# A change to a kernel

A Trainium2 kernel in raw Bass. Each change is traced through the code before it is run; then its result is given, and at the end why.

## The inputs

From the reference program:

~~~python
D_MODEL = 1024
BATCH = 1
SEQ = 256
DEPTH = 2
GRID_W = 64
CTX_LEN = 256
N_MIXERS = 2
HEAD_SIZE = 64
N_HEADS = D_MODEL // HEAD_SIZE
DECAY_LORA = 64
ICLR_LORA = 64
VRES_LORA = 32
GATE_LORA = 128
GN_EPS = 64e-5
N_DIR = 2
CHUNK = 128
SG_GROUPS = 16
SG_FFN = 4 * D_MODEL
SG_HALF = SG_FFN // 2
N_EXPERTS = 16
N_EXPERT_GROUPS = 4
TOP_K = 2
EXPERT_FFN = 512
N_MOD = 6
NORM_EPS = 1e-6
LN_EPS = 1e-5
kernel_name = "hybrid_rwkv7_chunksgu_groupmoe_prefix"
~~~

The reference program's inputs, by name, type and shape:

~~~text
x: float32 [1, 256, 1024]
c: float32 [1, 1024]
ctx: float32 [1, 256, 1024]
c_ctx: float32 [1024]
w_mod: float32 [2, 1024, 6144]
b_mod: float32 [2, 6144]
norm1_g: float32 [2, 1024]
norm2_g: float32 [2, 1024]
rw_mu: float32 [1, 6, 1024]
rw_wr: float32 [1, 1024, 1024]
rw_wk: float32 [1, 1024, 1024]
rw_wv: float32 [1, 1024, 1024]
rw_wo: float32 [1, 1024, 1024]
rw_w0: float32 [1, 2, 1024]
rw_w1: float32 [1, 2, 1024, 64]
rw_w2: float32 [1, 2, 64, 1024]
rw_a0: float32 [1, 2, 1024]
rw_a1: float32 [1, 2, 1024, 64]
rw_a2: float32 [1, 2, 64, 1024]
rw_v0: float32 [0, 1024]
rw_v1: float32 [0, 1024, 32]
rw_v2: float32 [0, 32, 1024]
rw_g1: float32 [1, 1024, 128]
rw_g2: float32 [1, 128, 1024]
rw_kk: float32 [1, 1024]
rw_ka: float32 [1, 1024]
rw_rk: float32 [1, 16, 64]
rw_lnx_g: float32 [1, 1024]
rw_lnx_b: float32 [1, 1024]
sg_w_in: float32 [1, 1024, 4096]
sg_b_in: float32 [1, 4096]
sg_ln_g: float32 [1, 2048]
sg_ln_b: float32 [1, 2048]
sg_w_s: float32 [1, 16, 128, 128]
sg_b_s: float32 [1, 16, 128]
sg_w_out: float32 [1, 2048, 1024]
w_router: float32 [1024, 16]
router_bias: float32 [16]
ex_w_gate: float32 [2, 16, 1024, 512]
ex_w_up: float32 [2, 16, 1024, 512]
ex_w_down: float32 [2, 16, 512, 1024]
final_g: float32 [1024]
~~~

## The kernel

This version passes the check below. Parts that the changes do not touch are left out, as marked.

~~~python
import concourse.bass as bass
from concourse import mybir
from contextlib import ExitStack
from math import exp
F32 = mybir.dt.float32
ACT = mybir.ActivationFunctionType
ALU = mybir.AluOpType
AX = mybir.AxisListType
P = 128
D = 1024
KT = D // P
T = 256
NT = T // P
HEADS, HS = 16, 64
# ... lines 15 to 17 left out
HALF = 2048
VG = HALF // P
# ... lines 20 to 22 left out
UNIT = 4096
RING = 6
DECAY = exp(-0.5)
LEVELS = [2, 4, 8, 16, 32, 64]
def bc(ap, dim, shape):
    return ap.unsqueeze(dim).broadcast_to(shape)
def build(nc, A, out):
    ctx = ExitStack()
    with ctx:
        def sem(name):
            return ctx.enter_context(nc.semaphore(name))
        ARENA = 53184
        arena = ctx.enter_context(nc.sbuf_tensor("arena", [P, ARENA], F32))
        psum = ctx.enter_context(nc.psum_tensor("psum", [P, 8 * 512], F32))
        def bank(i):
            return psum[:, 512 * i:512 * i + 512]
        class Place:
            def __init__(self, at):
                self.at = at
            def __call__(self, *dims):
# ... lines 43 to 45 left out
                ap = arena[:, self.at:self.at + n]
                self.at += n
                assert self.at <= ARENA, self.at
# ... lines 49 to 51 left out
                    ap = ap.rearrange("p (a b c) -> p a b c", b=dims[1], c=dims[2])
                return ap
        keep = Place(0)
        ident = keep(P)
        ones = keep(P)
# ... lines 57 to 63 stand in the diff
        before = keep(P)
        iota = keep(P)
        wr = keep(KT, EXPERTS)
        rbias = keep(EXPERTS)
        route = keep(512)
        plan = keep(2, 9).bitcast(mybir.dt.int32)
        KEEP_END = keep.at
        c_cols, ctx_cols = cols[:, 0, 0:8], cols[:, 0, 8:16]
# ... lines 72 to 75 left out
        kk_cols, ka_cols, rk_cols = cols[:, 0, 80:88], cols[:, 0, 88:96], cols[:, 0, 96:104]
# ... lines 77 to 79 left out
        RING_AT = KEEP_END
        ring = [arena[:, RING_AT + UNIT * s:RING_AT + UNIT * (s + 1)] for s in range(RING)]
        rw = Place(KEEP_END)
        kT = rw(KT, 2 * T)
        kkT = rw(KT, 2 * T)
        hones = rw(P)
# ... lines 86 to 90 left out
        tanw = rw(2 * T)
        loa = rw(2 * T)
        sigg = rw(T)
        lora2 = rw(3, D)
        omka = rw(KT)
        rksel = rw(KT, 2)
        smid, send = rw(KT), rw(KT)
        lmid, lend = rw(KT), rw(KT)
        bonus = rw(NT, HEADS)
# ... lines 100 to 105 stand in the diff
        xx = pj(KT, 2 * T)
        xj = [pj(KT, 2 * T), pj(KT, 2 * T)]
        slots2 = [pj(UNIT), pj(UNIT)]
# ... lines 109 to 116 stand in the diff
        buf1, buf2 = ck(HEADS, P), ck(HEADS, P)
        X, XT, T1 = ck(HEADS, P), ck(HEADS, P), ck(HEADS, P)
        sig, icl, D0, D1, E2 = ck(KT, P), ck(KT, P), ck(KT, P), ck(KT, P), ck(KT, P)
        W, U, S = ck(D), ck(D), ck(KT, P)
        yo = Place(TEMP_AT)
# ... lines 122 to 124 left out
        mx = Place(RING_AT + RING * UNIT)
# ... lines 126 to 128 left out
        gm = Place(mx.at)
# ... lines 130 to 137 left out
        ye = mx(D)
        uT = gm(VG, T)
        vtok = gm(NT, HALF)
        wsT = mx(VG, P)
        brow = mx(3, HALF)
        bsrow = mx(VG * P)
# ... lines 144 to 161 stand in the diff
        pr_mm, pr_ev = sem("pairs_done"), sem("pairs_masked")
        w1_mm, w1_ev = sem("w1_done"), sem("w1_ready")
        y1_mm, y1_ev = sem("y1_done"), sem("y1_added")
        xt2_r, tp_mm, tp_ev = sem("xt2_ready"), sem("x_transpose"), sem("xt_ready")
        t1_mm, t1_ev, x_mm, x_ev = map(sem, ("merge_nx", "merge_nx_masked", "merge_xnx", "merge_x_ready"))
        w_mm, w_ev, u_mm, u_ev, y_mm, y_ev, s_mm, s_ev, s_mid = map(sem, (
            "w_state_done", "w_ready", "u_done", "u_ready", "y_done", "y_added", "state_done", "state_next", "state_mid"))
        wo_in, ln_in = sem("wo_in"), sem("lnx_in")
        g_mm, g_ev, var_r, sd_r, y_r, y_T, yg_r, o_mm, x_r = map(sem, (
            "gate_done", "gate_ready", "var_ready", "sd_ready", "y_normed", "y_transposed", "yg_ready", "mixer_out_done", "x_mixed"))
        lg_mm, sc_r, m_r, rank_mm, ht_mm, ht_r, plan_r, moe_x = map(sem, (
            "logits_done", "scores_ready", "choice_ready", "ranks_done", "h_tok_transposed", "h_tok_ready",
            "plan_ready", "x_after_moe"))
        class Pass:
            def __init__(self, name):
                (self.picked, self.turned, self.given, self.gathered, self.staged, self.gate, self.up, self.silu,
                 self.hidden, self.hidden_turned, self.hidden_ready, self.down, self.out, self.scattered) = (
                    sem(f"{name}_{x}") for x in (
# ... lines 180 to 182 left out
        more_in = [sem(f"moe{l}_more_weights") for l in range(2)]
        gm_in = sem("gmlp_rows_in")
        u_pj, u_gl, v_pj, v_add, v_gl, v_ln0, v_sd, v_ln, ws_tr, ws_ev, sp_mm, sp_ev, go_mm = map(sem, (
            "u_proj", "u_gelu", "v_proj", "v_biased", "v_gelu", "v_var", "v_sd", "v_normed", "ws_transposed", "ws_ready",
            "spatial_done", "spatial_gated", "gmlp_out"))
        f_T, f_ev, stored = sem("out_transposed"), sem("out_ready"), sem("out_stored")
        CONSTS = [0]
        U_MOD0, U_EX0, U_MOD1 = 0, 12, 60
        U_WIN, U_WS, U_WOUT, U_EX1 = 72, 80, 81, 85
        U_EX = [U_EX0, U_EX1]
        def landed(eng, n):
            eng.wait_ge(loaded[n % RING], 16 * (n // RING + 1))
# ... lines 195 to 202 left out
            eng.wait_ge(plan_r, 2 * (l + 1))
            return eng.value_load(plan[0:1, l, 0:1], min_val=0, max_val=MORE)
        block = ctx.enter_context(nc.Block())
        @block.sync
        def _(sp):
# ... lines 208 to 222 stand in the diff
                             A[w][0].rearrange("(k p) (h f) -> h p k f", p=P, f=512)[h]).then_inc(pslot[n % 2], 16)
                if n == 1:
                    sp.wait_ge(mod_done, 12)
                    for i, w in enumerate(("rw_w1", "rw_a1")):
                        for d in range(2):
                            sp.dma_start(lora1[:, i, :, 64 * d:64 * d + 64],
                                         A[w][0, d].rearrange("(k p) c -> p k c", p=P)).then_inc(lora1_in, 16)
                    sp.dma_start(lora1[:, 2, :, :], A["rw_g1"][0].rearrange("(k p) c -> p k c", p=P))\
                      .then_inc(lora1_in, 16)
                    for i, w in enumerate(("rw_w2", "rw_a2")):
                        for d in range(2):
                            sp.dma_start(lora2[64 * d:64 * d + 64, i, :], A[w][0, d]).then_inc(lora2_in, 16)
                    sp.dma_start(lora2[:, 2, :], A["rw_g2"][0]).then_inc(lora2_in, 16)
            sp.wait_ge(til_r, 8)
            for h in range(2):
                sp.dma_start(wo[h].rearrange("p (k f) -> p k f", f=512),
                             A["rw_wo"][0].rearrange("(k p) (h f) -> h p k f", p=P, f=512)[h]).then_inc(wo_in, 16)
            sp.wait_ge(y_ev, 4)
            sp.dma_start(lng, A["rw_lnx_g"][0].partition_broadcast(P)).then_inc(ln_in, 16)
            sp.dma_start(lnb, A["rw_lnx_b"][0].partition_broadcast(P)).then_inc(ln_in, 16)
            def experts(l):
                src = [A["ex_w_gate"][l].rearrange("(i e) (k p) f -> i e p k f", p=P, e=2),
                       A["ex_w_up"][l].rearrange("(i e) (k p) f -> i e p k f", p=P, e=2),
                       A["ex_w_down"][l].rearrange("(i e) (k p) f -> i e p k f", p=P, e=2)]
                used = (moe_s[l].gate, moe_s[l].up, moe_s[l].down)
                def fetch(j, e, i, done):
                    s = ring[(U_EX[l] + 2 * j + e) % RING]
                    sp.dma_start(s.rearrange("p (k f) -> p k f", f=src[j].shape[-1]), src[j][i, e]).then_inc(done, 16)
                for j in range(3):
                    for e in range(2):
                        n = U_EX[l] + 2 * j + e
                        if l == 1:
                            sp.wait_ge(*freed[n - RING])
                        fetch(j, e, 0, loaded[n % RING])
                with sp.Fori(1, PAIRS) as i:
                    for j in range(3):
                        sp.wait_ge(used[j], i)
                        for e in range(2):
                            fetch(j, e, i, loaded[(U_EX[l] + 2 * j + e) % RING])
# ... lines 262 to 278 left out
            for u in range(12):
                freed[U_MOD1 + u] = (mod_done, 12 + u + 1)
# ... lines 281 to 287 left out
            for u in range(12):
                if u < RING:
                    sp.wait_ge(freed[U_MOD1 + u - RING], n_more + PAIRS)
                else:
                    sp.wait_ge(*freed[U_MOD1 + u - RING])
                unit(U_MOD1 + u, A["w_mod"][1].rearrange("(k p) (u f) -> u p k f", p=P, f=512)[u])
            sp.dma_start(brow[:, 0, :], A["sg_b_in"][0, HALF:2 * HALF].partition_broadcast(P)).then_inc(gm_in, 16)
            sp.dma_start(brow[:, 1, :], A["sg_ln_g"][0].partition_broadcast(P)).then_inc(gm_in, 16)
            sp.dma_start(brow[:, 2, :], A["sg_ln_b"][0].partition_broadcast(P)).then_inc(gm_in, 16)
            sp.dma_start(bsrow[0:1, :], A["sg_b_s"][0].rearrange("(a g) i -> a (g i)", a=1)).then_inc(gm_in, 16)
            for u in range(8):
                sp.wait_ge(*freed[U_WIN + u - RING])
                unit(U_WIN + u, A["sg_w_in"][0].rearrange("(k p) (u f) -> u p k f", p=P, f=512)[u])
            sp.wait_ge(*freed[U_WS - RING])
            s = U_WS % RING
            sp.dma_start(ring[s][:, 0:VG * P].rearrange("p (g j) -> p g j", j=P),
                         A["sg_w_s"][0].rearrange("g i j -> i g j")).then_inc(loaded[s], 16)
            for u in range(4):
                sp.wait_ge(*freed[U_WOUT + u - RING])
                unit(U_WOUT + u, A["sg_w_out"][0].rearrange("(u k p) f -> u p k f", p=P, k=4)[u])
            experts(1)
            sp.wait_ge(f_ev, 2)
            sp.dma_start(out[0].rearrange("(t p) d -> p t d", p=P), tok_out).then_inc(stored, 16)
# ... lines 311 to 327 stand in the diff
            def make(ins):
                made[0] += 1
                ins.then_inc(cst, 1)
                pool.wait_ge(cst, made[0])
            make(pool.memset(ident, 0.0))
            make(pool.memset(ones, 1.0))
            for i, v in enumerate((1e-6, 64e-5, 1e-5)):
# ... lines 335 to 340 left out
            make(pool.affine_select(out=ident, in_=ident, compare_op=ALU.not_equal, fill=1.0, base=0,
# ... lines 342 to 344 left out
            CONSTS[0] = made[0]
            pool.wait_ge(mod_done, 12)
            make(pool.memset(hones, 0.0))
# ... lines 348 to 350 left out
            make(pool.memset(rksel, 0.0))
            for h in range(2):
                make(pool.memset(hones[64 * h:64 * h + 64, 64 * h:64 * h + 64], 1.0))
            for d, (step, cm) in enumerate(((1, -1), (-1, 1))):
# ... lines 355 to 359 left out
            for d in range(2):
                for i, m in enumerate([1] + LEVELS):
# ... lines 362 to 368 left out
                                        pattern=[[-2 * m, P // (2 * m)], [0, m]], channel_multiplier=1))
            for d, m, v in views:
                first = m if d == 0 else 0
                make(pool.affine_select(out=v, in_=v, compare_op=ALU.is_ge, fill=0.0, base=first + m - 1,
                                        pattern=[[2 * m, P // (2 * m)], [0, m]], channel_multiplier=-1))
# ... lines 374 to 402 stand in the diff
                    hf, t = (q - 8) // 4, (q - 8) % 4
                    ins = act.copy(V[:, t, 512 * hf:512 * hf + 512], src)
                elif q < 24:
                    ins = act.copy(rT[:, q - 16, :], src[:, 0:T])
                elif q == 24:
                    ins = act.activation(tanw, src, ACT.Tanh)
                elif q == 25:
                    ins = act.copy(loa, src)
# ... lines 411 to 418 stand in the diff
                for m in range(8):
                    act.wait_ge(z_mm, 4 * n + m // 4 + 1)
                    if m == 0 and n > 0:
                        act.wait_ge(bk_tok, 4 * handed_before(n))
# ... lines 423 to 430 left out
                act.activation(smid, lmid, ACT.Exp, scale=-DECAY).then_inc(e_r, 1)
                act.activation(send, lend, ACT.Exp, scale=-DECAY).then_inc(e_r, 1)
                act.wait_ge(d0_r, n + 1)
                act.activation(E2, D1, ACT.Exp, scale=DECAY).then_inc(e_r, 1)
                act.activation(D0, D0, ACT.Exp, scale=-DECAY).then_inc(e_r, 1)
                act.wait_ge(e_r, 5 * n + 3)
                act.activation(D1, D1, ACT.Exp, scale=-DECAY).then_inc(e_r, 1)
                if not last:
                    for j, dst in enumerate((Btok, Btok, Ktok, Ktok)):
                        act.wait_ge(bk_T, 4 * handed_before(n) + j + 1)
                        act.copy(dst[:, 512 * (j % 2):512 * (j % 2) + 512], bank(4 + j)).then_inc(bk_tok, 1)
                act.wait_ge(w1_mm, 2 * n + 2)
                act.copy(W, psum[:, 0:1024]).then_inc(w1_ev, 1)
                for i in range(6):
                    for g in range(4):
                        act.wait_ge(tp_mm, 24 * n + 4 * i + g + 1)
                        dst = X if i == 0 else XT
                        act.copy(dst[:, 4 * g:4 * g + 4, :], bank(2 * g).rearrange("p (a b) -> p a b", b=P)).then_inc(tp_ev, 1)
                act.wait_ge(u_mm, 2 * n + 2)
                act.copy(U, psum[:, 1024:2048]).then_inc(u_ev, 1)
            act.wait_ge(g_mm, 4)
            act.copy(gT, psum[:, 2048:4096].rearrange("p (k t) -> p k t", t=T)).then_inc(g_ev, 1)
            act.wait_ge(var_r, 1)
            act.activation(yr, yv, ACT.Sqrt).then_inc(sd_r, 1)
            def router(l):
                act.wait_ge(lg_mm, l + 1)
                act.activation(route[:, 0:32], bank(1)[:, 0:32], ACT.Sigmoid).then_inc(sc_r, 1)
                for b in range(4):
                    act.wait_ge(ht_mm, 4 * l + b + 1)
                    act.copy(h2tok[:, b // 2, 512 * (b % 2):512 * (b % 2) + 512], bank(4 + b)).then_inc(ht_r, 1)
            def pair(Q, q):
                act.wait_ge(Q.gathered, q + 1)
                act.copy(xs, psum[:, 2048:3072].rearrange("p (k t) -> p k t", t=P)).then_inc(Q.staged, 1)
                act.wait_ge(Q.gate, q + 1)
                act.activation(sg, bank(4), ACT.Silu).then_inc(Q.silu, 1)
                act.wait_ge(Q.hidden_turned, q + 1)
                act.copy(heT, bank(6).rearrange("p (k t) -> p k t", t=P)).then_inc(Q.hidden_ready, 1)
            def moe(l):
                Q = moe_s[l]
                for b in range(4):
                    act.wait_ge(Q.turned, b + 1)
                    act.copy(giveT[:, 2 * b:2 * b + 2, :], bank(4 + b).rearrange("p (a t) -> p a t", t=T)).then_inc(Q.given, 1)
# ... lines 473 to 475 left out
                with act.Fori(0, MORE) as i:
                    with act.If(n_more > i):
                        act.wait_ge(Q.turned, i + 5)
                        act.copy(giveT[:, 0, :], bank(4)[:, 0:T]).then_inc(Q.given, 1)
                        pair(Q, i + PAIRS)
            act.wait_ge(x_r, 1)
# ... lines 482 to 487 stand in the diff
                act.wait_ge(u_pj, m // 2 * 2 + 2)
                act.activation(uT[:, m, :], bank(m // 2)[:, T * (m % 2):T * (m % 2) + T], ACT.Gelu,
                               bias=bu_cols[:, m:m + 1]).then_inc(u_gl, 1)
            for q in range(8):
# ... lines 492 to 494 left out
            for b in range(4):
                act.wait_ge(ws_tr, b + 1)
                act.copy(wsT[:, 4 * b:4 * b + 4, :], bank(b).rearrange("p (a j) -> p a j", j=P)).then_inc(ws_ev, 1)
            act.wait_ge(v_ln0, 2)
            act.activation(rstd, mv[:, :, 1], ACT.Sqrt, bias=epsc[:, 2:3]).then_inc(v_sd, 1)
            act.wait_ge(x_r, 2)
            norm(4, xT, sq, rs)
# ... lines 502 to 504 left out
            norm(5, xT, sq, rs)
            for t in range(2):
                act.wait_ge(f_T, 2 * t + 2)
                act.copy(tok_out[:, t, :], psum[:, 1024 + 1024 * t:2048 + 1024 * t]).then_inc(f_ev, 1)
        @block.vector
        def _(dve):
            steps = [0]
            def link(ins):
                steps[0] += 1
                ins.then_inc(dst, 1)
                dve.wait_ge(dst, steps[0])
            def send_step(ins):
# ... lines 517 to 523 stand in the diff
                m = modc[:, l, :, :]
                todo = [(0, m[:, 8:16, 1], n1_cols[0]), (1, m[:, 8:16, 0], n1_cols[0]), (2, m[:, 32:40, 0], n2_cols[0])] if l == 0 \
                    else [(3, m[:, 8:16, 0], n1_cols[1]), (4, m[:, 32:40, 0], n2_cols[1])]
                for i, sc, g in todo:
# ... lines 528 to 537 stand in the diff
                    else:
                        ins = dve.tensor_scalar(dest[:, k, :], dest[:, k, :], scale[:, k:k + 1], shift[:, k:k + 1], ALU.mult, ALU.add)
                    if k < KT - 1:
# ... lines 541 to 549 stand in the diff
                                       (Hh, KT, slice(0, T - 1), slice(1, T), slice(T - 1, T))):
                send_step(dve.tensor_tensor(xx[:, a:b, to], H[:, a:b, fr], H[:, a:b, to], ALU.subtract))
                send_step(dve.tensor_scalar(xx[:, a:b, edge], H[:, a:b, edge], -1.0, None, ALU.mult))
            for qd in range(4):
                for k in range(2 * qd, 2 * qd + 2):
                    hl, xl = H[:, k, T:2 * T], xx[:, k, T:2 * T]
                    if qd < 2:
                        g = lambda v: v.rearrange("p (r c) -> p r c", c=GRID_W)
                        to, fr = (slice(1, GRID_W), slice(0, GRID_W - 1))[::1 if qd == 0 else -1]
                        edge = slice(0, 1) if qd == 0 else slice(GRID_W - 1, GRID_W)
                        send_step(dve.tensor_tensor(g(xl)[:, :, to], g(hl)[:, :, fr], g(hl)[:, :, to], ALU.subtract))
                        send_step(dve.tensor_scalar(g(xl)[:, :, edge], g(hl)[:, :, edge], -1.0, None, ALU.mult))
                    else:
                        to, fr = (slice(GRID_W, T), slice(0, T - GRID_W))[::1 if qd == 2 else -1]
                        edge = slice(0, GRID_W) if qd == 2 else slice(T - GRID_W, T)
# ... lines 565 to 572 stand in the diff
                for k in range(KT):
# ... lines 574 to 597 stand in the diff
                tok = slice(P * c, P * c + P)
                dve.wait_ge(z_sig, 16 * n + 16)
                rev = slice(None, None, -1) if d else slice(None)
                for m in range(KT):
                    send_step(dve.tensor_tensor_scan(D1[:, m, rev], ones[:, rev], sig[:, m, rev], 0.0, ALU.mult, ALU.add))
                dve.wait_ge(dst, steps[0])
# ... lines 604 to 611 left out
                send_step(dve.tensor_tensor(BT, kkT[:, :, tok], icl, ALU.mult))
                for m in range(KT):
                    send_step(dve.tensor_scalar(KTl[:, m, :], icl[:, m, :], ka_cols[:, m:m + 1], omka[:, m:m + 1], ALU.mult, ALU.add))
                dve.wait_ge(dst, steps[0])
                link(dve.tensor_tensor(KTl, KTl, kT[:, :, tok], ALU.mult))
# ... lines 617 to 620 left out
                send_step(dve.scalar_tensor_tensor(out=AT, in0=kkT[:, :, tok], scalar=-1.0, in1=D0, op0=ALU.mult, op1=ALU.mult))
                send_step(dve.tensor_tensor(BT, BT, E2, ALU.mult))
                if lat:
                    send_step(dve.tensor_tensor(RT, rT[:, :, P * (c - 2):P * (c - 1)], D1, ALU.mult))
                dve.wait_ge(dst, steps[0])
# ... lines 626 to 633 left out
                if lat:
                    dve.wait_ge(bon_mm, nl + 1)
                    dve.tensor_tensor(bonus[:, c - 2, :], bonus[:, c - 2, :], bank(0)[:, 0:16], ALU.add).then_inc(bon_ev, 1)
                def masked(dest, b, mask, q):
                    dve.wait_ge(pr_mm, q)
                    dve.tensor_tensor(dest, bank(b).rearrange("p (a t) -> p a t", t=P), bc(mask, 1, [P, 4, P]), ALU.mult).then_inc(pr_ev, 1)
# ... lines 640 to 657 left out
                for g in range(4):
# ... lines 659 to 661 left out
                    dve.tensor_tensor(XT[:, hd, :], XT[:, hd, :], bc(ident, 1, [P, 4, P]), ALU.add).then_inc(xt2_r, 1)
                for l in range(6):
# ... lines 664 to 668 left out
                    for g in range(4):
                        hd = slice(4 * g, 4 * g + 4)
                        dve.wait_ge(x_mm, 24 * n + 4 * l + g + 1)
                        dest = (X if l < 5 else XT)[:, hd, :]
                        if l == 0 or l == 5:
                            dve.wait_ge(tp_ev, 24 * n + (4 * (0 if l == 0 else 5)) + g + 1)
                        dve.tensor_tensor(dest, dest, bank(2 * g + 1).rearrange("p (a t) -> p a t", t=P), ALU.add).then_inc(x_ev, 1)
# ... lines 676 to 717 left out
            def residual(src, gate, s, q0, done, fin):
                for m in range(KT):
                    dve.wait_ge(s, q0 + (m // 2 * 2 + 2 if done else 1))
                    ins = dve.scalar_tensor_tensor(out=xT[:, m, :], in0=src(m), scalar=gate[:, m:m + 1], in1=xT[:, m, :],
# ... lines 722 to 724 left out
                    else:
                        dve.wait_ge(dst, steps[0])
# ... lines 727 to 729 left out
            def router(l):
                dve.wait_ge(small_in, 32)
                dve.wait_ge(sc_r, l + 1)
                dve.wait_ge(cst, CONSTS[0])
                R = route
# ... lines 735 to 739 left out
                hi, lo = R[:, 64:80].rearrange("p (g e) -> p g e", e=2), R[:, 80:96].rearrange("p (g e) -> p g e", e=2)
# ... lines 741 to 834 left out
            def pair(Q, q):
# ... lines 836 to 839 left out
                dve.tensor_copy(ye, psum[:, 3072:4096]).then_inc(Q.out, 1)
# ... lines 841 to 855 left out
            norm(2, xT, h2T, gs[:, 2, :], modc[:, 0, 24:32, 0], rs)
# ... lines 857 to 860 left out
            norm(3, xT, h2T, gs[:, 3, :], modc[:, 1, 0:8, 0], rs)
# ... lines 862 to 866 left out
            for t in range(2):
                for u in range(4):
                    dve.wait_ge(v_gl, 2 * u + t + 1)
                    send_step(dve.bn_stats(stat[:, t, u, :], vtok[:, t, 512 * u:512 * u + 512]))
                dve.wait_ge(dst, steps[0])
# ... lines 872 to 874 left out
            link(dve.reciprocal(rstd, rstd))
# ... lines 876 to 883 left out
            residual(halfbank(0), modc[:, 1, 16:24, 0], go_mm, 3, False, x_r)
            dve.wait_ge(x_r, 2)
            norm(4, xT, h2T, gs[:, 4, :], modc[:, 1, 24:32, 0], rs)
# ... lines 887 to 889 left out
            norm(5, xT, h2T, fin_cols, None, rs)
        @block.tensor
        def _(pe):
            def product(dest, lhs, rhs, k):
# ... lines 894 to 966 stand in the diff
                return 8 * (h // 8) + 4 * (h % 2) + h % 8 // 2
            def rows_of(h):
                return slice(64 * (h % 2), 64 * (h % 2) + 64)
            for n, (d, c) in enumerate(STEPS):
                lat, last, first = c >= 2, n % 4 == 3, n % 4 == 0
                nl, ns = lat_before(n), handed_before(n)
                rows = slice(64 * d, 64 * d + 64)
# ... lines 974 to 977 left out
                for i, src in enumerate((tanw, loa)):
                    for m in range(8):
                        mm = pe.matmul(psum[:, 1024 * i + P * m:1024 * i + P * m + P], lora2[rows, i, P * m:P * m + P],
                                       src[rows, P * c:P * c + P], start=True, stop=True)
                        if m % 4 == 3:
                            mm.then_inc(z_mm, 1)
                if lat:
                    pe.wait_ge(prod_r, nl + 1)
                    pe.wait_ge(z_sig, 16 * n + 16)
                    for m in range(8):
                        mm = pe.matmul(bank(0)[:, 2 * m:2 * m + 2], sig[:, m, :], rksel[:, m, :], start=True, stop=True)
# ... lines 989 to 995 left out
                if not last:
                    for j, src in enumerate((BT, BT, KTl, KTl)):
                        for m in range(4):
                            mm = pe.transpose(bank(4 + j)[:, P * m:P * m + P], src[:, 4 * (j % 2) + m, :], ident)
# ... lines 1000 to 1111 left out
            def router(l, q):
                pe.wait_ge(n_h, q + 1)
# ... lines 1114 to 1124 left out
                R = bank(3)
# ... lines 1126 to 1175 left out
            def moe(l):
                def weights(i):
                    def wait(j):
                        for e in range(2):
                            n = U_EX[l] + 2 * j + e
                            at = 16 * (n // RING + 1)
                            pe.wait_ge(loaded[n % RING], at if i is None else i * 16 + at)
# ... lines 1183 to 1197 left out
                with pe.Fori(0, MORE) as i:
                    with pe.If(n_more > i):
                        pe.wait_ge(Q.picked, i * 11 + 15)
                        for t in range(NT):
                            mm = pe.transpose(bank(4)[:, P * t:P * t + P], gpick[:, t, 0:P], ident)
                        mm.then_inc(Q.turned, 1)
                        gather(Q, None, i + 5)
                        expert_pair(l, Q, i + PAIRS, lambda j: pe.wait_ge(more_in[l], i * 96 + 96))
                        scatter(Q, i + PAIRS, 0)
# ... lines 1207 to 1213 stand in the diff
            pe.wait_ge(moe_x, 8)
            for m in range(16):
                n = U_WIN + m // 4
                landed(pe, n)
                w = ring[n % RING].rearrange("p (k f) -> p k f", f=512)
                product(bank(m // 2)[:, T * (m % 2):T * (m % 2) + T], lambda k: w[:, k, P * (m % 4):P * (m % 4) + P],
                        lambda k: h2T[:, k, :], KT).then_inc(u_pj, 1)
            for q in range(8):
                u, t = q // 2, q % 2
                n = U_WIN + 4 + u
                landed(pe, n)
                pe.wait_ge(u_gl, 2 * q + 2)
                w = ring[n % RING].rearrange("p (k f) -> p k f", f=512)
                product(bank(q), lambda k: h2T[:, k, P * t:P * t + P], lambda k: w[:, k, :], KT).then_inc(v_pj, 1)
            landed(pe, U_WS)
            wsr = ring[U_WS % RING][:, 0:VG * P].rearrange("p (g j) -> p g j", j=P)
            for b in range(4):
                pe.wait_ge(v_add, b + 1)
                for a in range(4):
                    mm = pe.transpose(bank(b)[:, P * a:P * a + P], wsr[:, 4 * b + a, :], ident)
# ... lines 1234 to 1237 left out
            for g in range(VG):
                if g >= 8:
                    pe.wait_ge(sp_ev, g // 2 * 2 - 6)
                for t in range(2):
                    dest = bank(4 + g // 2 % 4)[:, T * (g % 2) + P * t:T * (g % 2) + P * t + P]
                    pe.matmul(dest, vtok[:, t, P * g:P * g + P], wsT[:, g, :], start=True, stop=False)
                    mm = pe.matmul(dest, ones[0:1, :], bsrow[0:1, P * g:P * g + P], start=False, stop=True)
                mm.then_inc(sp_mm, 1)
            for u in range(4):
                n = U_WOUT + u
                landed(pe, n)
                pe.wait_ge(sp_ev, 4 * u + 4)
                w = ring[n % RING].rearrange("p (k f) -> p k f", f=D)
# ... lines 1251 to 1262 left out
            pe.wait_ge(n_h, 6)
# ... lines 1264 to 1287 left out
~~~

## The check

Each version is built for the chip and then run in the instruction-level simulator with its race detector on. The run must end, and the outputs must be finite and agree with the reference within bounds. A version can fail by a data race, a semaphore race, a deadlock, NaN or inf, wrong values, a read of memory that it has not written, or a refusal by the build. The simulator fills memory that was never written with NaN and refuses most reads of bytes that still belong to an earlier tile. The race detector takes semaphore waits and drains, with what follows from them, as order. Queue order serves between TensorE's matmuls and transposes, except in the row-tile case below; on another engine it does not order a compute instruction's write after an earlier compute instruction's read, whatever the distance. It also counts as data races, when nothing orders them, two engines on one PSUM bank and 32-partition quadrant, reads included; two matmuls from different row tiles of one tiling mode into one bank and quadrant; and two Pool instructions in which different Q7 cores both read or both write the same 16 partitions, the cores being counted from each operand's start partition. A wait on an engine's compute instruction covers its earlier compute instructions. Most reads of SBUF or PSUM bytes last written under another tensor's name are refused, padding included.

## Change 1, to the kernel above

~~~diff
--- before.py
+++ after.py
@@ -57,7 +57,8 @@
         xT = keep(KT, T)
         cols = keep(3, P)
         modc = keep(2, 48, 2)
-        silc = keep(KT, 2)
+        silc = keep(KT, 32)
+        modsel = keep(2)
         gs = keep(5, KT)
         epsc = keep(4)
         tie = keep(16)
@@ -100,6 +101,7 @@
         Yacc = rw(NT, D)
         TEMP_AT = rw.at
         wo = [arena[:, KEEP_END + UNIT * s:KEEP_END + UNIT * (s + 1)] for s in range(2)]
+        kk_tmp = [tanw, loa]
         lora1 = arena[:, TEMP_AT - NT * D:TEMP_AT + 1024].rearrange("p (w k c) -> p w k c", w=3, c=P)
         pj = Place(TEMP_AT + 1024)
         hT = pj(KT, 2 * T)
@@ -109,8 +111,10 @@
         xtok = arena[:, pj.at - 4 * UNIT:pj.at - 3 * UNIT].rearrange("p (t d) -> p t d", d=D)
         xcT = xx[:, 0:4, :].rearrange("p a b -> p (a b)").rearrange("p (k t) -> p k t", t=T)
         sq0 = xx[:, 4:8, :].rearrange("p a b -> p (a b)").rearrange("p (k t) -> p k t", t=T)
+        crow = arena[0:16, pj.at - UNIT + 384:pj.at - UNIT + 512]
         prow = arena[:, pj.at - UNIT:pj.at - UNIT + 3 * P].rearrange("p (a b) -> p a b", b=P)
-        rs0 = arena[:, pj.at - 3 * UNIT:pj.at - 3 * UNIT + T]
+        modrow0 = arena[:, pj.at - UNIT + 512:pj.at - UNIT + 512 + 1024].rearrange("p (a b) -> p a b", b=512)
+        rs0 = [arena[:, pj.at - 3 * UNIT + T * i:pj.at - 3 * UNIT + T * i + T] for i in range(2)]
         ck = Place(TEMP_AT)
         AT, BT, KTl, RT = ck(KT, P), ck(KT, P), ck(KT, P), ck(KT, P)
         Btok, Ktok = ck(D), ck(D)
@@ -144,18 +148,20 @@
         stat = mx(2, 4, 6)
         mv = mx(2, 2)
         rstd = mx(2)
+        modrow1 = ye.rearrange("p (a b) -> p a b", b=512)
         tok_out = h2tok
         cst = sem("constants_made")
         rows_in, x_in, small_in, lora1_in, lora2_in = map(sem, ("rows_in", "x_in", "small_in", "lora1_in", "lora2_in"))
         rows_T, cols_ready, sil_ready = sem("rows_transposed"), sem("cols_ready"), sem("silu_ready")
         x_T, xT_ready = sem("x_transposed"), sem("xT_ready")
         loaded = [sem(f"unit_loaded{s}") for s in range(RING)]
-        mod_done = sem("mod_unit_done")
+        mod_done, mod_row, mod_cols = sem("mod_unit_done"), sem("mod_row_ready"), sem("mod_cols_done")
+        c_in, c_T, silc0 = sem("c_in"), sem("c_transposed"), sem("silu_zeros")
         n_sq, n_ss, n_rt, n_h = sem("norm_squares"), sem("norm_sum"), sem("norm_root"), sem("norm_ready")
         dst = sem("dve_step")
         xj_ready, pj_mm, pj_ev = sem("mix_ready"), sem("proj_done"), sem("proj_evacuated")
         pslot = [sem("proj_loaded0"), sem("proj_loaded1")]
-        kk_sq, kk_ss, kk_mx, kk_rt, kk_ready = map(sem, ("kk_squares", "kk_sums", "kk_max", "kk_root", "kk_ready"))
+        kk_raw, kk_sq, kk_ss, kk_mx, kk_rt, kk_ready = map(sem, ("kk_raw", "kk_squares", "kk_sums", "kk_max", "kk_root", "kk_ready"))
         z_mm, z_sig, lmid_r, d0_r, e_r = map(sem, ("z_done", "z_sigmoid", "mid_ready", "log_excl", "exps_ready"))
         til_r, prod_r, bon_mm, bon_ev = map(sem, ("tilde_ready", "bonus_prod", "bonus_done", "bonus_added"))
         bk_T, bk_tok = sem("tok_transposed"), sem("tok_ready")
@@ -208,15 +214,19 @@
             def unit(n, src):
                 sp.dma_start(ring[n % RING].rearrange("p (k f) -> p k f", f=src.shape[-1]), src)\
                   .then_inc(loaded[n % RING], 16)
-            sp.dma_start(xtok[:, 0:2, :], A["ctx"][0].rearrange("(t p) d -> p t d", p=P)).then_inc(x_in, 16)
-            sp.dma_start(xtok[:, 2:4, :], A["x"][0].rearrange("(t p) d -> p t d", p=P)).then_inc(x_in, 16)
+            for i, name in enumerate(("c", "c_ctx")):
+                src = A[name].rearrange("a b -> (a b)") if len(A[name].shape) == 2 else A[name]
+                sp.dma_start(crow[8 * i:8 * i + 8, :], src.rearrange("(r p) -> r p", p=P)).then_inc(c_in, 16)
             for u in range(12):
+                if u == RING:
+                    for i, name in enumerate(("ctx", "x")):
+                        sp.dma_start(xtok[:, 2 * i:2 * i + 2, :], A[name][0].rearrange("(t p) d -> p t d", p=P)).then_inc(x_in, 16)
                 if u >= RING:
                     sp.wait_ge(mod_done, u - RING + 1)
                 unit(U_MOD0 + u, A["w_mod"][0].rearrange("(k p) (u f) -> u p k f", p=P, f=512)[u])
             for n, (w, h) in enumerate([(w, h) for w in ("rw_wk", "rw_wv", "rw_wr") for h in range(2)]):
-                if n == 0:
-                    sp.wait_ge(x_T, 16)
+                if n == 1:
+                    sp.wait_ge(mod_cols, 12)
                 if n >= 2:
                     sp.wait_ge(pj_mm, 4 * (n - 1))
                 sp.dma_start(slots2[n % 2].rearrange("p (k f) -> p k f", f=512),
@@ -311,17 +321,6 @@
             sp.wait_ge(stored, 16)
         @block.gpsimd
         def _(pool):
-            at = 0
-            for name, n in (("c", 8), ("c_ctx", 8), ("norm1_g", 16), ("norm2_g", 16), ("rw_w0", 16), ("rw_a0", 16),
-                            ("rw_kk", 8), ("rw_ka", 8), ("rw_rk", 8), ("final_g", 8)):
-                src = A[name]
-                while len(src.shape) > 1:
-                    src = src.rearrange("a b c -> (a b c)") if len(src.shape) == 3 else src.rearrange("a b -> (a b)")
-                pool.dma_start(prow[at:at + n, 0, :], src.rearrange("(r p) -> r p", p=P)).then_inc(rows_in, 16)
-                at += n
-            pool.dma_start(prow[at:at + 16, 0, :], A["sg_b_in"][0, 0:HALF].rearrange("(r p) -> r p", p=P)).then_inc(rows_in, 16)
-            pool.dma_start(prow[0:96, 1, :], A["b_mod"].rearrange("l (r p) -> (l r) p", p=P)).then_inc(rows_in, 16)
-            pool.dma_start(prow[0:48, 2, :], A["rw_mu"][0].rearrange("j (r p) -> (j r) p", p=P)).then_inc(rows_in, 16)
             pool.dma_start(wr, A["w_router"].rearrange("(k p) e -> p k e", p=P)).then_inc(small_in, 16)
             pool.dma_start(rbias, A["router_bias"].partition_broadcast(P)).then_inc(small_in, 16)
             made = [0]
@@ -374,29 +373,55 @@
             CONSTS.append(made[0])
         @block.scalar
         def _(act):
+            at = 0
+            for name, n in (("c", 8), ("c_ctx", 8), ("norm1_g", 16), ("norm2_g", 16), ("rw_w0", 16), ("rw_a0", 16),
+                            ("rw_kk", 8), ("rw_ka", 8), ("rw_rk", 8), ("final_g", 8)):
+                src = A[name]
+                while len(src.shape) > 1:
+                    src = src.rearrange("a b c -> (a b c)") if len(src.shape) == 3 else src.rearrange("a b -> (a b)")
+                act.dma_start(prow[at:at + n, 0, :], src.rearrange("(r p) -> r p", p=P)).then_inc(rows_in, 16)
+                at += n
+            act.dma_start(prow[at:at + 16, 0, :], A["sg_b_in"][0, 0:HALF].rearrange("(r p) -> r p", p=P)).then_inc(rows_in, 16)
+            act.dma_start(prow[0:96, 1, :], A["b_mod"].rearrange("l (r p) -> (l r) p", p=P)).then_inc(rows_in, 16)
+            act.dma_start(prow[0:48, 2, :], A["rw_mu"][0].rearrange("j (r p) -> (j r) p", p=P)).then_inc(rows_in, 16)
+            act.wait_ge(cst, CONSTS[0])
+            act.wait_ge(c_T, 1)
+            act.wait_ge(silc0, 1)
+            act.activation(silc[:, :, 0], bank(4)[:, 0:8], ACT.Silu).then_inc(sil_ready, 1)
+            act.activation(silc[:, :, 1], bank(4)[:, 8:16], ACT.Silu).then_inc(sil_ready, 1)
             act.wait_ge(rows_T, 3)
             act.wait_ge(cst, CONSTS[0])
             for i in range(3):
                 n = (P, 96, 48)[i]
                 act.copy(cols[:, i, 0:n], bank(0)[:, P * i:P * i + n]).then_inc(cols_ready, 1)
-            act.wait_ge(cols_ready, 3)
-            act.activation(silc[:, :, 0], c_cols, ACT.Silu).then_inc(sil_ready, 1)
-            act.activation(silc[:, :, 1], ctx_cols, ACT.Silu).then_inc(sil_ready, 1)
+            def mod_rows(l, us):
+                rows = (modrow0, modrow1)[l]
+                for u in us:
+                    act.wait_ge(mod_done, 12 * l + u + 1)
+                    if u >= 2:
+                        act.wait_ge(mod_cols, 12 * l + u - 1)
+                    act.copy(rows[:, u % 2, :], bank(5 + u % 2)).then_inc(mod_row, 1)
+            mod_rows(0, range(8))
             for b in range(8):
                 act.wait_ge(x_T, 4 * b + 4)
                 dst = xcT if b < 4 else xT
-                act.copy(dst[:, 2 * (b % 4):2 * (b % 4) + 2, :], bank(b).rearrange("p (a t) -> p a t", t=T)).then_inc(xT_ready, 1)
+                act.copy(dst[:, 2 * (b % 4):2 * (b % 4) + 2, :], bank(b % 4).rearrange("p (a t) -> p a t", t=T)).then_inc(xT_ready, 1)
+            mod_rows(0, range(8, 12))
             def norm(q, src, sqb, rsb):
                 act.activation(sqb, src, ACT.Square).then_inc(n_sq, 1)
                 act.wait_ge(n_ss, q + 1)
                 act.activation(rsb, bank(0)[:, 0:T], ACT.Sqrt, bias=epsc[:, 0:1], scale=1.0 / D).then_inc(n_rt, 1)
             act.wait_ge(xT_ready, 8)
-            norm(0, xcT, sq0, rs0)
-            act.wait_ge(n_h, 1)
-            norm(1, xT, sq0, rs0)
+            norm(0, xcT, sq0, rs0[0])
+            norm(1, xT, sq0, rs0[1])
+            def kk_root(m):
+                act.wait_ge(kk_mx, m + 1)
+                act.activation(kk_tmp[m % 2], kk_tmp[m % 2], ACT.Sqrt).then_inc(kk_rt, 1)
             for q in range(27):
                 act.wait_ge(pj_mm, q + 1)
-                src = bank(q % 8)
+                src = bank(q % 7)
+                if q == 24:
+                    act.wait_ge(kk_ready, 1)
                 if q < 8:
                     ins = act.copy(kT[:, q, :], src)
                 elif q < 16:
@@ -411,8 +436,8 @@
                 else:
                     ins = act.activation(sigg, src[:, 0:T], ACT.Sigmoid)
                 ins.then_inc(pj_ev, 1)
-            act.wait_ge(kk_mx, 8)
-            act.activation(xj[1], xj[1], ACT.Sqrt).then_inc(kk_rt, 1)
+                if 10 <= q < 18:
+                    kk_root(q - 10)
             for n, (d, c) in enumerate(STEPS):
                 lat, last = c >= 2, n % 4 == 3
                 nl = lat_before(n)
@@ -482,6 +507,7 @@
             norm(2, xT, sq, rs)
             router(0)
             moe(0)
+            mod_rows(1, range(12))
             act.wait_ge(moe_x, 8)
             norm(3, xT, sq, rs)
             for m in range(16):
@@ -517,7 +543,7 @@
                 steps[0] += 1
                 ins.then_inc(dst, 1)
             def mods(l):
-                dve.wait_ge(mod_done, 12 * (l + 1))
+                dve.wait_ge(mod_cols, 12 * (l + 1))
                 dve.wait_ge(cols_ready, 3)
                 link(dve.tensor_tensor(modc[:, l, :, :], bank(7)[:, 0:96].rearrange("p (a b) -> p a b", b=2),
                                        bc(bm_cols[l], 2, [P, 48, 2]), ALU.add))
@@ -528,10 +554,11 @@
                     ins = dve.scalar_tensor_tensor(out=gs[:, i, :], in0=sc, scalar=1.0, in1=g, op0=ALU.add, op1=ALU.mult)
                     send_step(ins)
                 dve.wait_ge(dst, steps[0])
-            def norm(q, src, dest, scale, shift, rsb):
+            def normed(q, src, dest, rsb):
                 dve.wait_ge(n_rt, q + 1)
                 link(dve.reciprocal(rsb, rsb))
                 link(dve.tensor_tensor(dest, src, bc(rsb, 1, [P, KT, T]), ALU.mult))
+            def modulated(dest, scale, shift):
                 for k in range(KT):
                     if shift is None:
                         ins = dve.tensor_scalar(dest[:, k, :], dest[:, k, :], scale[:, k:k + 1], None, ALU.mult)
@@ -541,9 +568,17 @@
                         send_step(ins)
                 dve.wait_ge(dst, steps[0])
                 ins.then_inc(n_h, 1)
+            def norm(q, src, dest, scale, shift, rsb):
+                normed(q, src, dest, rsb)
+                modulated(dest, scale, shift)
+            dve.memset(silc, 0.0).then_inc(silc0, 1)
+            dve.wait_ge(cst, CONSTS[0])
+            link(dve.tensor_reduce(modsel, ident.rearrange("p (j w) -> p w j", w=32)[:, 0:2, :], AX.X, ALU.add))
+            normed(0, xcT, hT[:, :, 0:T], rs0[0])
+            normed(1, xT, hT[:, :, T:2 * T], rs0[1])
             mods(0)
-            norm(0, xcT, hT[:, :, 0:T], gs[:, 0, :], modc[:, 0, 0:8, 1], rs0)
-            norm(1, xT, hT[:, :, T:2 * T], gs[:, 1, :], modc[:, 0, 0:8, 0], rs0)
+            modulated(hT[:, :, 0:T], gs[:, 0, :], modc[:, 0, 0:8, 1])
+            modulated(hT[:, :, T:2 * T], gs[:, 1, :], modc[:, 0, 0:8, 0])
             dve.wait_ge(n_h, 2)
             H, Hh = hT, KT // 2
             for a, b, to, fr, edge in ((0, Hh, slice(1, T), slice(0, T - 1), slice(0, 1)),
@@ -565,8 +600,34 @@
                         send_step(dve.tensor_tensor(xl[:, to], hl[:, fr], hl[:, to], ALU.subtract))
                         send_step(dve.tensor_scalar(xl[:, edge], hl[:, edge], -1.0, None, ALU.mult))
             dve.wait_ge(dst, steps[0])
+            def kk_norms():
+                dve.wait_ge(pj_ev, 8)
+                dve.wait_ge(cst, CONSTS[1])
+                for m in range(KT):
+                    dve.tensor_scalar(kkT[:, m, :], kT[:, m, :], kk_cols[:, m:m + 1], None, ALU.mult).then_inc(kk_raw, 1)
+                dve.wait_ge(kk_raw, 8)
+                def squares(m):
+                    dve.tensor_tensor(kk_tmp[m % 2], kkT[:, m, :], kkT[:, m, :], ALU.mult).then_inc(kk_sq, 1)
+                squares(0)
+                squares(1)
+                for m in range(KT):
+                    tmp = kk_tmp[m % 2]
+                    dve.wait_ge(kk_ss, m + 1)
+                    dve.tensor_scalar(tmp, bank(7), 1e-24, None, ALU.max).then_inc(kk_mx, 1)
+                    dve.wait_ge(kk_rt, m + 1)
+                    link(dve.reciprocal(tmp, tmp))
+                    link(dve.tensor_tensor(kkT[:, m, :], kkT[:, m, :], tmp, ALU.mult))
+                    if m + 2 < KT:
+                        squares(m + 2)
+                link(dve.tensor_scalar(omka, ka_cols, -1.0, 1.0, ALU.mult, ALU.add))
+                for h in range(2):
+                    link(dve.tensor_copy(rksel[64 * h:64 * h + 64, :, h], rk_cols[64 * h:64 * h + 64, :]))
+                dve.memset(bonus, 0.0).then_inc(kk_ready, 1)
+                dve.wait_ge(kk_ready, 1)
             read_by = (8, 16, 24, 25, 26, 27)
             for i, j in enumerate((2, 3, 0, 1, 4, 5)):
+                if i == 3:
+                    kk_norms()
                 if i >= 2:
                     dve.wait_ge(pj_mm, read_by[i - 2])
                 lo = T if j in (0, 5) else 0
@@ -574,24 +635,6 @@
                     dve.scalar_tensor_tensor(out=xj[i % 2][:, k, lo:2 * T], in0=xx[:, k, lo:2 * T],
                                              scalar=mu_cols[j][:, k:k + 1], in1=H[:, k, lo:2 * T],
                                              op0=ALU.mult, op1=ALU.add).then_inc(xj_ready, 1)
-            dve.wait_ge(pj_ev, 27)
-            dve.wait_ge(cst, CONSTS[1])
-            for k in range(KT):
-                send_step(dve.tensor_scalar(kkT[:, k, :], kT[:, k, :], kk_cols[:, k:k + 1], None, ALU.mult))
-            dve.wait_ge(dst, steps[0])
-            for k in range(KT):
-                dve.tensor_tensor(xj[0][:, k, :], kkT[:, k, :], kkT[:, k, :], ALU.mult).then_inc(kk_sq, 1)
-            for k in range(KT):
-                dve.wait_ge(kk_ss, k + 1)
-                dve.tensor_scalar(xj[1][:, k, :], bank(k), 1e-24, None, ALU.max).then_inc(kk_mx, 1)
-            dve.wait_ge(kk_rt, 1)
-            link(dve.reciprocal(xj[1], xj[1]))
-            link(dve.tensor_tensor(kkT, kkT, xj[1], ALU.mult))
-            link(dve.tensor_scalar(omka, ka_cols, -1.0, 1.0, ALU.mult, ALU.add))
-            for h in range(2):
-                send_step(dve.tensor_copy(rksel[64 * h:64 * h + 64, :, h], rk_cols[64 * h:64 * h + 64, :]))
-            dve.memset(bonus, 0.0).then_inc(kk_ready, 1)
-            dve.wait_ge(kk_ready, 1)
             for n, (d, c) in enumerate(STEPS):
                 lat, last, first = c >= 2, n % 4 == 3, n % 4 == 0
                 nl, ns = lat_before(n), handed_before(n)
@@ -894,73 +937,105 @@
                 for i in range(k):
                     mm = pe.matmul(dest, lhs(i), rhs(i), start=(i == 0), stop=(i == k - 1))
                 return mm
+            def mod_unit(l, u):
+                n = (U_MOD0, U_MOD1)[l] + u
+                landed(pe, n)
+                if u >= 2:
+                    pe.wait_ge(mod_row, 12 * l + u - 1)
+                for k in range(KT):
+                    at = slice(32 * (k % 4), 32 * (k % 4) + 32)
+                    mm = pe.matmul(bank(5 + u % 2)[at, :], silc[:, k, :], ring[n % RING][:, 512 * k:512 * k + 512],
+                                   start=(k < 4), stop=(k >= 4))
+                mm.then_inc(mod_done, 1)
+            def mod_turn(l, u):
+                pe.wait_ge(mod_row, 12 * l + u + 1)
+                for m in range(4):
+                    j = 4 * u + m
+                    mm = pe.matmul(bank(7)[:, 2 * j:2 * j + 2], (modrow0, modrow1)[l][:, u % 2, P * m:P * m + P], modsel,
+                                   start=True, stop=True)
+                mm.then_inc(mod_cols, 1)
             pe.wait_ge(cst, CONSTS[0])
-            pe.wait_ge(rows_in, 16 * 13)
-            for i in range(3):
-                n = (P, 96, 48)[i]
-                pe.transpose(bank(0)[:, P * i:P * i + n], prow[0:n, i, :], ident[0:n, 0:n]).then_inc(rows_T, 1)
-            pe.wait_ge(cols_ready, 3)
-            pe.wait_ge(x_in, 32)
-            for b in range(8):
-                for a in range(2):
-                    for t in range(2):
-                        k = 2 * (b % 4) + a
-                        pe.transpose(bank(b)[:, T * a + P * t:T * a + P * t + P],
-                                     xtok[:, 2 * (b // 4) + t, P * k:P * k + P], ident).then_inc(x_T, 1)
-            def modulation(l):
+            pe.wait_ge(c_in, 32)
+            pe.transpose(bank(4)[:, 0:16], crow, ident[0:16, 0:16]).then_inc(c_T, 1)
+            pe.wait_ge(sil_ready, 2)
+            pe.wait_ge(dst, 1)
+            for u in range(12):
+                mod_unit(0, u)
+                if u:
+                    mod_turn(0, u - 1)
+                if u == 1:
+                    pe.wait_ge(rows_in, 16 * 13)
+                    for i in range(3):
+                        n = (P, 96, 48)[i]
+                        pe.transpose(bank(0)[:, P * i:P * i + n], prow[0:n, i, :], ident[0:n, 0:n]).then_inc(rows_T, 1)
+                if u == 7:
+                    pe.wait_ge(cols_ready, 3)
+                    pe.wait_ge(x_in, 32)
+                    for b in range(8):
+                        if b >= 4:
+                            pe.wait_ge(xT_ready, b - 3)
+                        for a in range(2):
+                            for t in range(2):
+                                k = 2 * (b % 4) + a
+                                pe.transpose(bank(b % 4)[:, T * a + P * t:T * a + P * t + P],
+                                             xtok[:, 2 * (b // 4) + t, P * k:P * k + P], ident).then_inc(x_T, 1)
+            mod_turn(0, 11)
+            def modulation1():
                 for u in range(12):
-                    landed(pe, (U_MOD0, U_MOD1)[l] + u)
-                    w = ring[((U_MOD0, U_MOD1)[l] + u) % RING].rearrange("p (k f) -> p k f", f=512)
-                    for m in range(4):
-                        j = 4 * u + m
-                        mm = product(bank(7)[:, 2 * j:2 * j + 2], lambda k: w[:, k, P * m:P * m + P], lambda k: silc[:, k, :], KT)
-                    mm.then_inc(mod_done, 1)
+                    mod_unit(1, u)
+                    if u:
+                        mod_turn(1, u - 1)
+                mod_turn(1, 11)
             def norm(q, sqb):
                 pe.wait_ge(n_sq, q + 1)
                 product(bank(0)[:, 0:T], lambda k: ones, lambda k: sqb[:, k, :], KT).then_inc(n_ss, 1)
-            pe.wait_ge(sil_ready, 2)
             pe.wait_ge(xT_ready, 8)
-            modulation(0)
             norm(0, sq0)
+            pe.wait_ge(n_rt, 1)
             norm(1, sq0)
             pe.wait_ge(n_rt, 2)
             def slot(n):
                 pe.wait_ge(pslot[n % 2], 16 * (n // 2 + 1))
                 return slots2[n % 2].rearrange("p (k f) -> p k f", f=512)
+            def kk_sum(m):
+                pe.wait_ge(kk_sq, m + 1)
+                if m:
+                    pe.wait_ge(kk_mx, m)
+                pe.matmul(bank(7), hones, kk_tmp[m % 2], start=True, stop=True).then_inc(kk_ss, 1)
             q = 0
             for m in range(8):
                 if m % 4 == 0:
                     w = slot(m // 4)
                 if m == 0:
                     pe.wait_ge(xj_ready, 8)
-                product(bank(q % 8), lambda k: w[:, k, P * (m % 4):P * (m % 4) + P], lambda k: xj[0][:, k, :], KT).then_inc(pj_mm, 1)
+                if q >= 7:
+                    pe.wait_ge(pj_ev, q - 6)
+                product(bank(q % 7), lambda k: w[:, k, P * (m % 4):P * (m % 4) + P], lambda k: xj[0][:, k, :], KT).then_inc(pj_mm, 1)
                 q += 1
             pe.wait_ge(xj_ready, 16)
             for hf in range(2):
                 w = slot(2 + hf)
                 for t in range(4):
-                    pe.wait_ge(pj_ev, q - 7)
-                    product(bank(q % 8), lambda k: xj[1][:, k, P * t:P * t + P], lambda k: w[:, k, :], KT).then_inc(pj_mm, 1)
+                    pe.wait_ge(pj_ev, q - 6)
+                    product(bank(q % 7), lambda k: xj[1][:, k, P * t:P * t + P], lambda k: w[:, k, :], KT).then_inc(pj_mm, 1)
                     q += 1
+                    kk_sum(q - 9)
             pe.wait_ge(xj_ready, 24)
             for m in range(8):
                 if m % 4 == 0:
                     w = slot(4 + m // 4)
-                pe.wait_ge(pj_ev, q - 7)
-                product(bank(q % 8)[:, 0:T], lambda k: w[:, k, P * (m % 4):P * (m % 4) + P], lambda k: xj[0][:, k, T:2 * T], KT).then_inc(pj_mm, 1)
+                pe.wait_ge(pj_ev, q - 6)
+                product(bank(q % 7)[:, 0:T], lambda k: w[:, k, P * (m % 4):P * (m % 4) + P], lambda k: xj[0][:, k, T:2 * T], KT).then_inc(pj_mm, 1)
                 q += 1
             pe.wait_ge(lora1_in, 80)
             for i in range(3):
                 pe.wait_ge(xj_ready, 32 + 8 * i)
-                pe.wait_ge(pj_ev, q - 7)
+                pe.wait_ge(pj_ev, q - 6)
                 src = xj[(1, 0, 1)[i]]
                 lo = T if i == 2 else 0
-                product(bank(q % 8)[:, 0:2 * T - lo], lambda k: lora1[:, i, k, :], lambda k: src[:, k, lo:2 * T], KT).then_inc(pj_mm, 1)
+                product(bank(q % 7)[:, 0:2 * T - lo], lambda k: lora1[:, i, k, :], lambda k: src[:, k, lo:2 * T], KT).then_inc(pj_mm, 1)
                 q += 1
             pe.wait_ge(pj_ev, q)
-            for k in range(KT):
-                pe.wait_ge(kk_sq, k + 1)
-                pe.matmul(bank(k), hones, xj[0][:, k, :], start=True, stop=True).then_inc(kk_ss, 1)
             pe.wait_ge(kk_ready, 1)
             pe.wait_ge(lora2_in, 80)
             def place(h):
@@ -1207,7 +1282,7 @@
             norm(2, sq)
             router(0, 2)
             moe(0)
-            modulation(1)
+            modulation1()
             norm(3, sq)
             pe.wait_ge(n_h, 4)
             pe.wait_ge(n_rt, 4)
~~~

### Trace

1. The diff, in order.
- Buffers in `keep`: `silc` grows from (8,2) to (8,32) and `modsel` (2) is new, 242 cells more.
- `kk_tmp` aliases `tanw`, `loa`. `crow` and `modrow0` join `prow` in the last unit of `pj` (`slots2[1]`). `rs0` becomes two rows in `xj[1]`. `modrow1` aliases `ye`.
- Semaphores `mod_row`, `mod_cols`, `c_in`, `c_T`, `silc0`, `kk_raw` are new.
- SP: c rows into `crow`; `xtok` loads move to `u == RING`; the projection wait moves to `mod_cols` 12 at `n == 1`.
- Pool loses the 13 row loads and ACT gains them, then SiLU from bank 4, `mod_rows`, x copies from banks `b % 4`, and `kk_root`.
- DVE: `norm` is split, `modsel` is built, and `kk_norms` moves between projections.
- PE: `mod_unit` (banks 5, 6), `mod_turn` (bank 7), row and x transposes inside the unit loop, banks `q % 7`, `kk_sum` in bank 7.

2. Space. The printed `keep` items come to 4128 cells after the change. The `rw` and `mx` lines that would complete the sums against `ARENA` = 53184 are left out, so the total cannot be formed.
For `pj`, hT, xx, xj[0], xj[1], slots2[0], slots2[1] are six units, so `crow` at +384..512 and `modrow0` at +512..1536 lie in slots2[1] beside `prow` at 0..384, disjoint from it.

3. Who writes `silc` and `modsel` before their first read? DVE's `dve.memset(silc, 0.0).then_inc(silc0, 1)` comes first, ACT waits `silc0` 1 and writes columns 0 and 1, and PE waits `sil_ready` 2. Columns 2..31 are zeros by then.
`modsel` is a reduce of `ident` viewed as p, w, j, so modsel[p, w] is 1 where p % 32 == w. It goes through `link`, DVE's first `dst` increment, and PE has `pe.wait_ge(dst, 1)`. Both have a writer ahead of the reader.

4. Is `mod_unit` legal and is its sum right? For k = 0..7 the output is `bank(5+u%2)[at, :]` with `at` starting at 0, 32, 64, 96, 0, 32, 64, 96. lhsT is [128, 32], rhs is [128, 512], and the output is 512 fp32, one bank.
`start=(k < 4)` opens each of the four quadrants once, and k = 4..7 add. The Trainium skill's PSUM page says that groups in different quadrants of one bank are independent, because the clear goes by bank and quadrant. All contraction spans are 128 rows, so no two row tiles meet. `mod_turn` then multiplies by `modsel`, which sums rows p % 32 == w over the quadrants. The arithmetic holds.

5. First instructions by engine. SP loads `crow` and units 0..5 with no wait. ACT issues its 13 row DMAs, then waits `cst`, `c_T` 1 and `silc0` 1.
PE waits `cst` and `c_in` 32, transposes `crow` [16,128] into bank 4, increments `c_T`, and waits `sil_ready` 2. ACT runs two SiLU activations from bank 4. PE goes on. No cycle so far.

6. What does ACT do next? In program order:
`act.wait_ge(rows_T, 3)`, `act.wait_ge(cst, CONSTS[0])`, three copies with `.then_inc(cols_ready, 1)`, and only then `mod_rows(0, range(8))`, which holds the only increment of `mod_row`.
So ACT cannot raise `mod_row` above 0 before `rows_T` reaches 3.

7. What does PE do to bring `rows_T` to 3? The loop body runs `mod_unit(0, u)`, then `if u: mod_turn(0, u - 1)`, then `if u == 1:` the three row transposes.
u = 0: `landed`, eight matmuls into bank 5, `mod_done` = 1; no turn, no rows.
u = 1: eight matmuls into bank 6 (`u >= 2` is false), `mod_done` = 2. Then `mod_turn(0, 0)` executes `pe.wait_ge(mod_row, 12 * l + u + 1)` = `mod_row` ≥ 1. The row transposes stand after this call.
PE therefore stops with `mod_row` = 0 and `rows_T` = 0.

8. Could anything else free either side? `rows_T` is incremented only by the three `pe.transpose(... prow ...)` instructions, behind PE's wait. `mod_row` is incremented only in ACT's `mod_rows`, behind ACT's `rows_T` wait. Each engine runs one instruction stream, and a wait holds those behind it; the Trainium skill's reorder of LDWEIGHTS pulls weight loads ahead, not transposes past a semaphore wait. The cycle is closed: PE needs ACT's copy of unit 0, and ACT needs PE's row transposes. No data or timing alters it.

9. What do the others do meanwhile? SP issues units 6 and 7 after `mod_done` 1 and 2, then waits at u = 8 for `mod_done` 3. DVE stops at `normed(0, ...)` on `n_rt` 1, and Pool at `mod_done` 12. All five wait.

10. Can an earlier race or bad read come first? Before the stop the accesses include: bank 4 (PE write, then ACT read after `c_T`), banks 5 and 6 (PE only), ring units (waited through `loaded`), and `crow`, `prow` and `xtok` by DMA into disjoint bytes. Unit 6 overwrites ring slot 0 after `mod_done` 1, which the last matmul of unit 0 raises. Nothing is unordered there.

11. Remaining places, briefly. For later trips the handshake would balance: unit u waits `mod_row` u-1, copy u waits `mod_cols` u-1, turn u waits `mod_row` u+1. The x transposes at u = 7 come after turn 6, and ACT copies rows 0..7 before x, with unit 7 already issued, so that point has no cycle. slots2[1] is reloaded after `mod_cols` 12, past the last read of `modrow0`. hT may share bytes with the ring's end, but `n_rt` 1 follows every mod matmul.
`kk_tmp` uses `tanw` and `loa` before q = 24, where ACT waits `kk_ready` 1. None of these is reached.

12. Weighing. The crossed waits in steps 6 and 7 hold on every schedule and come within the first two modulation units. A refusal for space stays possible, as its lines are left out, but nothing printed shows it. The forecast is a deadlock: PE in `mod_turn(0, 0)` on `mod_row`, ACT on `rows_T`.

Verdict before the run: it deadlocks (chance of passing: 3 in 100).

### Result

The version deadlocked.

~~~text
DeadlockException: Deadlock detected!
simulate(): machine quiescent with 41 timeline(s) still parked — deadlock:
  core 0 I-1728: parked on SemWait { wait: SyncWait { sync_type: semaphore, id: 125, ant_name: Some("norm_root"), wait_mode: sem_ge_imm, wait_value: Some(1), wait_reg: None }, receive_overhead_ns: 7 }
  core 0 I-411: parked on SemWait { wait: SyncWait { sync_type: semaphore, id: 117, ant_name: Some("mod_unit_done"), wait_mode: sem_ge_imm, wait_value: Some(12), wait_reg: None }, receive_overhead_ns: 35 }
  core 0 I-4172: parked on SemWait { wait: SyncWait { sync_type: semaphore, id: 118, ant_name: Some("mod_row_ready"), wait_mode: sem_ge_imm, wait_value: Some(1), wait_reg: None }, receive_overhead_ns: 29 }
[cut]
~~~

## Trying a fix

Steps 6 and 7 found this. I-4172, parked on `mod_row_ready` at 1, is PE in `mod_turn(0, 0)`; I-1728 (`norm_root` 1) and I-411 (`mod_unit_done` 12) are the DVE and Pool waits of step 9. The row transposes must precede the first turn.

~~~diff
--- before.py
+++ after.py
@@ -964,5 +964,5 @@
                 if u:
                     mod_turn(0, u - 1)
-                if u == 1:
+                if u == 0:
                     pe.wait_ge(rows_in, 16 * 13)
                     for i in range(3):
~~~

At u = 0 no turn runs, so PE reaches the three row transposes after waiting only for loads; ACT then copies `cols` and unit 0, and `mod_row` reaches 1. Bank 0 stays free until u = 7, behind `cols_ready` 3. No count or space changes. The later handshakes and the `kk` exchange balance when recounted. The main risk is a hidden second fault, likeliest where `modulation1` now uses banks 5 and 6 after left-out expert lines. Chance of passing: 83 in 100.

The patched version passed the check.

The run confirms that the moved transposes end the deadlock and that the rest of change 1 passes; the patched version was not run on a chip. It cures the fault and adds no wait. What it gives up is an overlap: unit 1's matmuls now stand behind the `rows_in` wait. "must precede the first turn" is too strong: ACT copying unit 0 before its `rows_T` wait would also break the cycle.

## Why change 1 failed

A wait holds everything behind it in its own engine's stream, so two handshakes between the same two engines need program orders in which neither engine waits for an increment the other issues only after its own blocked wait. Before the change, PE made the row transposes ahead of all modulation work and no `mod_row` handshake existed, so the `rows_T` wait could not be crossed. By the code, a chip would hang too, since nothing else raises either semaphore (not run).

The trace in hindsight. The forecast was right, and by the real cause: steps 6 to 8 decide it and hold. Step 9's waits for DVE and Pool agree with the message. ACT's wait on `rows_T` is not among the printed lines; it rests on the code and on the patched run.

Steps 2 and 11 rested partly on left-out lines: the space total and whether `hT` shares bytes with the ring. This result reached the simulator, so the build did not refuse this version; the patched version shows that the rest of the change stands in the simulator once the order is mended.

To carry over. When a change interleaves a new two-engine handshake with an older one, write each engine's waits and increments in program order for the first trips. Check that neither engine waits for an increment the other issues only after its own blocked wait.
